# A change to a kernel

A Trainium2 kernel in Tile. Each change is traced through the code before it is run; then its result is given, and at the end why.

## The inputs

From the reference program:

~~~python
D_MODEL = 1024
BATCH = 1
SEQ = 512
DEPTH = 2
GRID_W = 64
CTX_LEN = 256
HEAD_DIM = 64
ROPE_BASE = 10000.0
NORM_EPS = 1e-6
NEG_INF = -1e30
Q_BLOCK = 128
DIFF_HEADS = 4
DIFF_WIDTH = DIFF_HEADS * 2 * HEAD_DIM
NA_HEADS = 8
NA_WIDTH = NA_HEADS * HEAD_DIM
NA_MAX_ROWS = 8
NA_COLS = 16
AB_Q_COLS = DIFF_WIDTH + NA_WIDTH
AB_IN = 3 * DIFF_WIDTH + 3 * NA_WIDTH
AB_OUT = DIFF_WIDTH + NA_WIDTH
GQA_HEADS = 16
GQA_KV_HEADS = 4
GQA_GROUP = GQA_HEADS // GQA_KV_HEADS
SWA_WINDOW = 128
C_Q_COLS = GQA_HEADS * HEAD_DIM
C_KV_COLS = GQA_KV_HEADS * HEAD_DIM
C_IN = C_Q_COLS + 2 * C_KV_COLS
FFN_HIDDEN = (8 * D_MODEL + 3 * 256 - 1) // (3 * 256) * 256
N_EVEN = (DEPTH + 1) // 2
N_ODD = DEPTH // 2
kernel_name = "hybrid_diffattn_natten_swa_prefix_trunk"
_drawn_inputs = setup_inputs
def setup_inputs(seed: int = 0) -> dict:
    key = jax.random.key(seed)
    ks = jax.random.split(key, 19)
    nrm = lambda k, shape, std: jax.random.normal(k, shape, jnp.float32) * std
    D = D_MODEL
    return {
        'x': nrm(ks[0], (BATCH, SEQ, D), 1.0),
        'c': nrm(ks[1], (BATCH, D), 1.0),
        'ctx': nrm(ks[2], (BATCH, CTX_LEN, D), 1.0),
        'c_ctx': nrm(ks[3], (D,), 1.0),
        'ada_w': nrm(ks[4], (DEPTH, D, 6 * D), 0.5 * D ** -0.5),
        'ada_b': nrm(ks[5], (DEPTH, 6 * D), 0.02),
        'norm_g': 1.0 + nrm(ks[6], (DEPTH, 2, D), 0.01),
        'w_in_ab': nrm(ks[7], (N_EVEN, D, AB_IN), D ** -0.5),
        'w_out_ab': nrm(ks[8], (N_EVEN, AB_OUT, D), AB_OUT ** -0.5),
        'diff_lambda': nrm(ks[9], (N_EVEN, 4, HEAD_DIM), 0.1),
        'diff_sub_g': 1.0 + nrm(ks[10], (N_EVEN, 2 * HEAD_DIM), 0.01),
        'na_rpb': nrm(ks[11], (N_EVEN, NA_HEADS, 2 * NA_MAX_ROWS - 1, 2 * NA_COLS - 1), 0.1),
        'w_in_c': nrm(ks[12], (N_ODD, D, C_IN), D ** -0.5),
        'w_out_c': nrm(ks[13], (N_ODD, C_Q_COLS, D), C_Q_COLS ** -0.5),
        'attn_sinks': nrm(ks[14], (N_ODD, GQA_HEADS), 0.5),
        'ffn_w1': nrm(ks[15], (DEPTH, D, FFN_HIDDEN), D ** -0.5),
        'ffn_w3': nrm(ks[16], (DEPTH, D, FFN_HIDDEN), D ** -0.5),
        'ffn_w2': nrm(ks[17], (DEPTH, FFN_HIDDEN, D), FFN_HIDDEN ** -0.5),
        'final_g': 1.0 + nrm(ks[18], (D,), 0.01),
    }
def setup_inputs(seed=0):
    import zlib
    import numpy as np
    out = dict(_drawn_inputs(seed))
    spreads = {}
    factors = {'norm_g': 8.0,
     'diff_lambda': 8.0,
     'diff_sub_g': 21.95,
     'na_rpb': 8.0,
     'attn_sinks': 8.0,
     'final_g': 32.686}
    for name, (base, spread) in spreads.items():
        noise = np.random.default_rng([zlib.crc32(name.encode()), seed]).standard_normal(out[name].shape)
        drawn = base * np.exp(spread * noise) if base else spread * noise
        out[name] = jnp.asarray(drawn.astype(out[name].dtype))
    for name, factor in factors.items():
        out[name] = (out[name] * factor).astype(out[name].dtype)
    return out
~~~

## The kernel

This version passes the check below. Parts that the changes do not touch are left out, as marked.

~~~python
from contextlib import ExitStack, nullcontext
import concourse.bass as bass
import concourse.tile as tile
from concourse import mybir
from concourse._compat import with_exitstack
from concourse.masks import make_identity
F32 = mybir.dt.float32
F32R = mybir.dt.float32r
AF = mybir.ActivationFunctionType
ALU = mybir.AluOpType
AX = mybir.AxisListType
PSUM = bass.MemoryType.PSUM
P = 128
D = 1024
KT = D // P
NX = 512
NC = 256
NT = NX + NC
# ... lines 19 to 23 left out
NEG = -1e30
GRP = 2
SWAP16 = list(range(16, 32)) + list(range(16))
def f32(ap):
    return ap.bitcast(F32)
# ... lines 29 to 56 left out
):
    nc = tc.nc
    const = ctx.enter_context(tc.tile_pool(name="const", bufs=1, reuse_waits="tile"))
    wpool = ctx.enter_context(tc.tile_pool(name="wpool", bufs=3, reuse_waits="tile"))
    hpool = ctx.enter_context(tc.tile_pool(name="hpool", bufs=1, reuse_waits="tile"))
    xpool = ctx.enter_context(tc.tile_pool(name="xpool", bufs=1, reuse_waits="tile"))
    dpool = ctx.enter_context(tc.tile_pool(name="dpool", bufs=1, space=bass.MemoryType.DRAM))
    ENG = mybir.EngineType
    by_hand = ExitStack()
    by_hand.enter_context(tc.manual_schedule(engines={ENG.PE, ENG.DVE, ENG.Activation, ENG.Pool, ENG.SP}))
    craw = const.tile([P, KT, 32], F32, name="craw")
    tables = const.tile([P, 2 * NX], F32, name="tables")
    cost, sint = tables[:, 0:NX], tables[:, NX : 2 * NX]
# ... lines 70 to 72 left out
    xr = [res_tile() for _ in range(KT)]
    c2 = [res_tile() for _ in range(KT // 2)]
    cr = [c2[k // 2][:, NC * (k % 2) : NC * (k % 2) + NC] for k in range(KT)]
    for k in range(KT):
        (nc.scalar if k in (1, 3, 5) else nc.sync).dma_start(xr[k], xT[:, k, :])
    ident = const.tile([P, P], F32, name="ident")
# ... lines 79 to 91 left out
    snk = const.tile([P, 16], F32, name="snk")
    neglam = const.tile([P, 1], F32, name="neglam")
    mod = [const.tile([P, 6, 2, KT], F32, name=f"mod{l}") for l in range(2)]
# ... lines 95 to 100 left out
        def add(self, src, kind="w", eng=None):
            self.items.append((src, kind, eng or nc.vector))
        def add_made(self, srcs, fn, small=False):
# ... lines 104 to 107 left out
            raw = self.pools["raw"]().tile([P, 1024], F32, tag="raw", name="raw")
            nc.sync.dma_start(raw if len(src.shape) == 2 else raw.rearrange("p (a n) -> p a n", a=src.shape[1]), src)
            return raw
        def request(self, upto):
            while len(self.raws) < min(upto, len(self.items)):
                src, kind, _ = self.items[len(self.raws)]
                if kind == "made":
                    self.raws.append([self.load(z) for z in src])
                    continue
                pool, tag = (self.pools["ada"], "ada") if kind == "ada" and self.pools.get("ada") else (wpool, "raw")
                raw = pool.tile([P, 1024], F32, tag=tag, name="raw")
                nc.sync.dma_start(raw, src)
                self.raws.append(raw)
# ... lines 121 to 144 left out
        def next(self, ahead=2, more=0):
            self.make(self.at + 1 + ahead)
            self.request(len(self.loaded) + more if more else min(self.at + 4, len(self.loaded) + 3))
            self.at += 1
            return self.loaded[self.at - 1]
        def part_tiles(self):
            pool = self.pools["parts"]()
            return [pool.tile([P, 1024], F32R, tag=z, name=z) for z in ("wh", "wl")]
# ... lines 153 to 158 left out
    S = Stream()
    def split(hi, lo, src, scale=1.0):
        nc.scalar.activation(hi, src, AF.Copy, scale=scale)
        return nc.vector.tensor_sub(lo, src, f32(hi))
    def split_by_dma(hi, lo, src):
        nc.scalar.activation(lo, src, AF.Copy, scale=-1.0)
        nc.gpsimd.dma_start(f32(lo), src, accum_op=ALU.add)
        nc.scalar.copy(hi, src)
    def mm3(ps, wh, wl, xh, xl, n=KT):
        for k in range(n):
            nc.tensor.matmul(ps, wh(k), xh(k), start=k == 0, stop=False)
            nc.tensor.matmul(ps, wh(k), xl(k), start=False, stop=False)
            end = nc.tensor.matmul(ps, wl(k), xh(k), start=False, stop=k == n - 1)
        return end
    def keep_busy(ps, n, after=None):
        for _ in range(n):
# ... lines 175 to 179 left out
    before = [None]
    def wo_slices(t, i):
        return [(lambda k, v=z.rearrange("p (i k m) -> p i k m", i=2, m=P)[:, i]: v[:, k, :]) for z in t]
    def wslice(t, m=P):
        v = t.rearrange("p (k m) -> p k m", m=m)
        return lambda k: v[:, k, :]
# ... lines 186 to 191 left out
        pt = psum()
# ... lines 193 to 200 left out
        for j0, nj, l, s, k0 in pieces:
# ... lines 202 to 215 left out
        nc.vector.scalar_tensor_tensor(junk, raw, 1.0, cs[0], op0=ALU.mult, op1=ALU.mult, accum_out=col[:, 0])
        nc.vector.scalar_tensor_tensor(junk, raw, 1.0, cs[1], op0=ALU.mult, op1=ALU.mult, accum_out=col[:, 1])
# ... lines 218 to 220 left out
    class PoolMap:
        def __init__(self, **tags):
            self.tags = tags
        def tile(self, shape, dtype, tag, name, **kw):
            pool, t, bufs = self.tags[tag]
            return pool.tile(shape, dtype, tag=t, name=name, bufs=bufs)
# ... lines 227 to 234 left out
    def rstd_of(ps, accs, dim, pool):
        n = accs[0].shape[-1]
        for i, a in enumerate(accs):
            nc.tensor.matmul(ps[:, 0:n], ones, a, start=i == 0, stop=i == len(accs) - 1)
        return rstd_from(ps, n, dim, pool)
    def rstd_from(ps, n, dim, pool):
        v = pool.tile([P, n], F32, tag="ns_v", name="ns_v")
        y = pool.tile([P, n], F32, tag="ns_y", name="ns_y")
        t = pool.tile([P, n], F32, tag="ns_t", name="ns_t")
        nc.scalar.activation(t, ps[:, 0:n], AF.Ln, bias=epst, scale=1.0 / dim)
        nc.vector.tensor_scalar(v, ps[:, 0:n], 1.0 / dim, EPS, op0=ALU.mult, op1=ALU.add)
        nc.scalar.activation(y, t, AF.Exp, scale=-0.5)
# ... lines 247 to 268 left out
    hx, hc = [t[:, :, 0:NX] for t in hb], [t[:, :, NX:NT] for t in hb]
    def h_make(k, h, xk, r, l, i, v, pool):
        n = h.shape[-1]
        t = pool.tile([P, n], F32, tag="ns_h", name="ns_h", bufs=2)
        b = mod[l][:, 3 * i, v, k : k + 1]
        nc.vector.scalar_tensor_tensor(t, xk, amod[l][:, i, v, k : k + 1], r, op0=ALU.mult, op1=ALU.mult)
        act = nc.scalar.activation(h[:, 0, :], t, AF.Identity, bias=b, scale=1.0)
        h_made.append((act, nc.vector.scalar_tensor_tensor(h[:, 1, :], t, b, f32(h[:, 0, :]), op0=ALU.add, op1=ALU.subtract)))
        return act
    xh = lambda k: hx[k][:, 0, :]
    xl = lambda k: hx[k][:, 1, :]
    ch = lambda k: hc[k][:, 0, :]
    cl = lambda k: hc[k][:, 1, :]
    def evac_pair(dst, col, n, src, scale):
        c = slice(col, col + n)
        for j in range(2):
            a = slice(64 * j, 64 * j + 64)
            nc.scalar.activation(dst[a, j, c], src[a, :], AF.Copy, scale=scale)
        for j in range(2):
            a, o = slice(64 * j, 64 * j + 64), slice(64 - 64 * j, 128 - 64 * j)
            nc.vector.scalar_tensor_tensor(
                dst[o, j, c], src[a, :], scale, f32(dst[a, j, c]), op0=ALU.mult, op1=ALU.subtract
            )
    def evac_whole(dst, col, n, src, scale):
        c = slice(col, col + n)
        nc.scalar.activation(dst[:, 0, c], src, AF.Copy, scale=scale)
        nc.vector.scalar_tensor_tensor(dst[:, 1, c], src, scale, f32(dst[:, 0, c]), op0=ALU.mult, op1=ALU.subtract)
    def rope_of(ps, pool, t=None):
        if t is None:
            t = pool.tile([P, NX], F32, tag="rt", name="rt", bufs=2)
        u = pool.tile([P, NX], F32, tag="ru", name="ru", bufs=1)
        nc.vector.stream_shuffle(u, ps, mask=SWAP16)
        nc.vector.tensor_mul(t, ps, cost)
        nc.gpsimd.tensor_mul(u, u, sint)
        nc.gpsimd.tensor_add(t, t, u)
        return t
    def unbroken(products):
        last = None
# ... lines 307 to 316 left out
    def values(o, terms):
        unbroken([
            lambda n=n, c=c, v=v, p=p, cols=cols: nc.tensor.matmul(
                (lambda z: z if len(p(c).shape) == 2 else z.rearrange("p (a n) -> p a n", n=P))(o[64 * c : 64 * c + 64, cols]),
                v(c), p(c), start=n == 0, stop=n == len(terms) - 1,
            )
            for n, (v, p, cols) in enumerate(terms)
            for c in (1, 0)
        ])
    def swap_halves(dst, src):
        nc.sync.dma_start(f32(dst[0:64]), f32(src[64:128]))
        nc.sync.dma_start(f32(dst[64:128]), f32(src[0:64]))
# ... lines 329 to 341 left out
    def run_steps(steps, fillers):
        prev = None
        for n, (a, b) in enumerate(steps):
            a()
            if prev:
                prev()
            prev = b
            for f in fillers[n] if n < len(fillers) else []:
                f()
        prev()
    def spread(items, n):
        out_ = [[] for _ in range(n)]
        for i, f in enumerate(items):
            out_[i * n // len(items)].append(f)
        return out_
    plain = [0, 1]
    supers = [[0, 1, 2], [3, 4, 5], [6, 7, 8], [9, 10]]
    def half(t, i):
        return t[:, 512 * i : 512 * i + 512]
    def pair_weights(l, p, pool):
        state = []
        def fn(raw):
            if raw:
                (a11, a12), (a21, a22) = ([half(z, i) for i in range(2)] for z in raw)
                sums = [pool.tile([P, 1024], F32, tag="sum", name="sum") for _ in range(2)]
# ... lines 367 to 385 left out
        hi, lo = S.part_tiles()
# ... lines 387 to 408 left out
    def pair_weights0(p):
        raws, done = [], []
# ... lines 411 to 424 left out
                hi, lo = [small_parts[0].tile([P, 512], F32R, tag=t, name=t) for t in ("wh", "wl")]
# ... lines 426 to 434 left out
        hi, lo = S.part_tiles()
# ... lines 436 to 439 left out
        hi, lo = t[:, 0:1024], t[:, 1024:2048]
# ... lines 441 to 444 left out
        hi, lo = S.part_tiles()
# ... lines 446 to 452 left out
    def weights0():
# ... lines 454 to 459 left out
        for n, sg in enumerate(supers0):
            for p in sg:
                both = pair_weights0(p) if p not in plain else None
                for i in range(2):
                    if both:
                        both((w1, w3)[i])
# ... lines 466 to 469 left out
                            else:
                                S.add(w[0, 2 * p + i])
                    if n and p == sg[0] and i == 0:
                        add2(supers0[n - 1])
        for i, j in enumerate(hidden(supers0[-1])):
            S.add_made([w2[0, j * P : (j + 1) * P, :]], (lambda raw, i=i: last_parts(raw, i)) if i else dma_parts)
# ... lines 476 to 482 stand in the diff
    ada1 = [(0, 5, k) for k in range(KT // 2, KT)] + [(1, z, k) for z in range(6) for k in range(KT)]
    ada1_load, ada_raw = list(range(len(ada1))), []
    def ada_request(pool):
        if ada1_load:
            raw = pool.tile([P, 1024], F32, tag="ada", name="raw")
            nc.sync.dma_start(raw, ada_wT[KT // 2 + ada1_load.pop(0)])
            ada_raw.append(raw)
    with ExitStack() as st:
        sps = st.enter_context(tc.tile_pool(name="a_s", bufs=2, space=PSUM, reuse_waits="tile"))
        lin = st.enter_context(tc.tile_pool(name="a_lin", bufs=2, space=PSUM, reuse_waits="tile"))
        tps = st.enter_context(tc.tile_pool(name="a_t", bufs=2, space=PSUM, reuse_waits="tile"))
        linp = lambda: lin.tile([P, NX], F32, tag="lin", name="lin")
        tp = lambda shape=(P, 512): tps.tile(list(shape), F32, tag="t", name="t")
        sp2 = lambda shape=(P, 1024): sps.tile(list(shape), F32, tag="s", name="s")
# ... lines 497 to 505 left out
        sp = st.enter_context(tc.tile_pool(name="a_stack", bufs=2, reuse_waits="tile"))
        rp = st.enter_context(tc.tile_pool(name="a_rope", bufs=1, reuse_waits="tile"))
        rbuf = rp.tile([P, 2 * NX], F32, name="rbuf")
        rt = [rbuf[:, 0:NX], rbuf[:, NX : 2 * NX]]
        def qk_tiles(u):
# ... lines 511 to 514 left out
            if u < 4:
                units[u]["k2"] = sp.tile([P, 2, NT], F32R, tag="k2", name="k2", bufs=1)
        def qk_x(u, key, ps):
            col = NC + 64 if key == "q" and u >= 4 else NC
            scale = -0.125 if key == "q" else 1.0
# ... lines 520 to 523 left out
        def qk_c(u, key, w):
            wh, wl = w
            ps = linp()
            dst = units[u][key]
# ... lines 528 to 533 left out
        with ExitStack() as s0:
            p0 = s0.enter_context(tc.tile_pool(name="p0", bufs=1, reuse_waits="tile"))
            p1 = PoolMap(ns_v=(p0, "ns_s", 2), ns_y=(p0, "ns_y", 1), ns_t=(p0, "ns_t", 1))
            S.pools["raw"] = Turns(wpool)
            pa = s0.enter_context(tc.tile_pool(name="p0_ada", bufs=5, reuse_waits="tile"))
# ... lines 539 to 546 left out
                    t = z.tile([P, 1024], F32, tag="raw" if z is wpool else "ada", name="raw")
# ... lines 548 to 551 left out
                raw = wpool.tile([P, 1024], F32, tag="raw", name="raw")
# ... lines 553 to 585 left out
                sb = p0.tile([P, NX], F32, tag="ns_t", name="ada_acc")[:, 0:256]
# ... lines 587 to 602 left out
                return [pool.tile([P, 1024], F32R, tag=t, name=t) for t in ("wh", "wl")] + [raw]
# ... lines 604 to 676 left out
            t = p0.tile([P, NX], F32, tag="ns_v", name="ns_a")
# ... lines 678 to 729 left out
            rus = [rp.tile([P, NX], F32, tag="ru", name="ru", bufs=1), p0.tile([P, NX], F32, tag="ns_s", name="ru", bufs=2)]
# ... lines 731 to 739 left out
                t = p0.tile([P, NC], F32, tag="ns_h", name="ns_h", bufs=2)
# ... lines 741 to 775 left out
            lprod = p0.tile([P, NX], F32, tag="ns_v", name="lprod")[:, 0:P].rearrange("p (a d) -> p a d", d=64)
# ... lines 777 to 785 left out
        ap = st.enter_context(tc.tile_pool(name="a_work", bufs=2, reuse_waits="tile"))
        small = lambda name, n: ap.tile([P, n], F32, tag=name, name=name, bufs=4)
        asml = st.enter_context(tc.tile_pool(name="a_small", bufs=1, reuse_waits="tile"))
# ... lines 789 to 800 left out
            def f(g):
                if g == 0:
                    d["w"] = vload()
                    vunits[u] = sp.tile([P, 6, 256], F32, tag="v", name="v")
                ps = linp().rearrange("p (t c) -> p t c", t=2)
                v_group(ps, g, d["w"])
                nc.scalar.copy(vunits[u][:, 2 * g : 2 * g + 2, :], ps)
# ... lines 808 to 838 left out
            return ap.tile([P, *n, P], F32, tag="pt", name="pt", bufs=1)
        turned = {}
# ... lines 841 to 864 left out
                def b():
                    v = vunits[u // 2]
                    if i % 2 == 0:
                        turned["d"] = pt_tile(2, 6)
                    pt = turned["d"]
                    for k0, n in ((0, 4), (4, 2)):
                        t = tp((P, 4, P))
                        for k in range(n):
                            nc.tensor.transpose(t[:, k, :], d["p"][:, (k0 + k) * P : (k0 + k + 1) * P], ident)
                        nc.scalar.copy(pt[:, i % 2, k0 : k0 + n, :], t[:, 0:n, :])
                    if i % 2 == 0:
                        return
                    o = tp()
                    for k in range(6):
                        nc.tensor.matmul(o[:, 0 : 2 * P].rearrange("p (a n) -> p a n", a=2), v[:, k, vc], pt[:, :, k, :], start=(k == 0), stop=(k == 5))
                    nc.scalar.copy(at[:, NC + (i - 1) * P : NC + (i + 1) * P], o[:, 0 : 2 * P])
# ... lines 881 to 924 left out
        nbs = [ap.tile([P, 3, 256], F32, tag=f"nb{i}", name="nb", bufs=1) for i in range(2)]
# ... lines 926 to 983 left out
                    def term(k, n, cols):
                        return (lambda c: v[:, k, hv[c]], lambda c: flat[c][:, n, :], cols)
# ... lines 986 to 1025 left out
            def f(s_, k):
                if (s_, k) == (2, 0):
                    load_rows([tables, rbuf])
                junk = rp.tile([P, NX], F32, tag="ru", name="junk", bufs=1).bitcast(mybir.dt.bfloat16)
                raw = S.next()
                if s_ < 5:
                    return ada_rows(0, s_, k, [tables, rbuf], raw, junk)
                with tc.issue_after(last_sum[0].ins):
                    ada_rows(0, s_, k, [tables, rbuf], raw, junk)
# ... lines 1035 to 1047 left out
            def f():
                if m < KT - 1:
                    raw = ap.tile([P, NT], F32, tag="p", name="ar", bufs=5)
                    nc.sync.dma_start(raw, aT_dram[m])
                    parts = [(0, COLS, NC)]
                else:
                    raw = att0[m]
                    parts = [(0, COLS - 8, NC + 64), (COLS - 8, COLS, NC)]
                for c0, c1, a in parts:
                    z = [hx[m][:, i, :].rearrange("p (r c) -> p r c", r=ROWS)[:, :, c0:c1] for i in range(2)]
                    src = raw[:, a : a + ROWS * (c1 - c0)].rearrange("p (c r) -> p r c", r=ROWS)
                    nc.scalar.copy(z[0], src)
                    nc.vector.tensor_sub(z[1], src, f32(z[0]))
                split(hc[m][:, 0, :], hc[m][:, 1, :], raw[:, 0:NC])
# ... lines 1062 to 1079 left out
        def first_part(t):
            def f():
                w = S.next()
                for m in (2 * t, 2 * t + 1):
                    wo_chunk(m, w, "x", 0)
                    wo_chunk(m, w, "c", 0)
            return f
        steps, fillers = [], []
# ... lines 1088 to 1114 left out
        held = []
# ... lines 1116 to 1142 left out
    with ExitStack() as st:
        H = NT // 2
        fp = st.enter_context(tc.tile_pool(name="f_work", bufs=1, reuse_waits="tile"))
        small_parts.append(st.enter_context(tc.tile_pool(name="f_parts", bufs=1, reuse_waits="tile")))
        spool0.append(res_tile())
        apool = st.enter_context(tc.tile_pool(name="f_ada", bufs=2, reuse_waits="tile"))
# ... lines 1149 to 1154 left out
        fpp = Turns(*[st.enter_context(tc.tile_pool(name=f"f_ps{i}", bufs=1, space=PSUM, reuse_waits="tile")) for i in range(8)])
# ... lines 1156 to 1159 left out
        q_tile = lambda: fp.tile([P, 4 * H], F32, tag="q", name="q")
# ... lines 1161 to 1168 left out
            def tile(self, shape, dtype, tag, name, **kw):
                turn = self.tags[tag]
                turn.append(turn.pop(0))
                return self.places[turn[-1]]
# ... lines 1173 to 1187 left out
        side = {}
# ... lines 1189 to 1247 left out
        def seven(c, u, first=lambda: None, late=False):
# ... lines 1249 to 1286 left out
        cols = (slice(0, NX), slice(NX, NT))
# ... lines 1288 to 1307 left out
        def down_last(js):
            w = [S.next(3 - i, 1) for i in range(4)]
            part = lambda i, m: [z[:, m * P : (m + 1) * P] for z in w[i]]
# ... lines 1311 to 1326 left out
            sums = [spool0[0][:, NC * i : NC * i + NC] for i in range(2)]
            c_sums.extend(sq_sum(cr, Carve(sums + [q[:, NC * i : NC * i + NC] for i in range(2)])))
        rows(4, h_made[-1][1])
        for n, sg in enumerate(supers0):
            for p in sg:
# ... lines 1332 to 1340 left out
                else:
                    q = q_tile()
# ... lines 1343 to 1356 left out
                    g_made[:] = [nc.scalar.copy(g[:, 0, :], q), nc.vector.tensor_sub(g[:, 1, :], q, f32(g[:, 0, :]))]
                    end = g_made[1]
                    gt[2 * p], gt[2 * p + 1] = g[:, :, 0:NT], g[:, :, NT : 2 * NT]
# ... lines 1360 to 1362 left out
        down_last(hidden(supers0[-1]))
    with ExitStack() as st:
        sps = st.enter_context(tc.tile_pool(name="g_s", bufs=2, space=PSUM, reuse_waits="tile"))
        lin = st.enter_context(tc.tile_pool(name="g_lin", bufs=1, space=PSUM, reuse_waits="tile"))
        tps = st.enter_context(tc.tile_pool(name="g_t", bufs=3, space=PSUM, reuse_waits="tile"))
        npool = st.enter_context(tc.tile_pool(name="g_norm", bufs=1, reuse_waits="tile"))
        kp = st.enter_context(tc.tile_pool(name="g_kv", bufs=1, reuse_waits="tile"))
# ... lines 1370 to 1547 stand in the diff
        )
        r = rstd_of(tp(), sq_sum([x1[k][:, halves[1]] for k in range(KT)], nmap), D, nmap)
        for k in range(KT):
            act = h_make(k, hx[k][:, :, halves[1]], x1[k][:, halves[1]], r, 1, 1, 0, nmap)
        act_tables("silu_and_others", act)
        for k in range(KT):
            nc.sync.dma_start(f32(hx[k][:, :, halves[0]]), f32(hc[k]))
    with ExitStack() as st:
        fp = st.enter_context(tc.tile_pool(name="h_work", bufs=1, reuse_waits="tile"))
        npool = PoolMap(
            ns_a0=(fp, "s", 2), ns_a1=(fp, "s", 2), ns_s=(fp, "q", 2), ns_h=(fp, "q", 2),
            ns_v=(fp, "s", 2), ns_y=(fp, "s", 2), ns_t=(fp, "s4", 1),
        )
        wmore = st.enter_context(tc.tile_pool(name="h_parts", bufs=3, reuse_waits="tile"))
        rmore = st.enter_context(tc.tile_pool(name="h_raw", bufs=1, reuse_waits="tile"))
        spool.append(st.enter_context(tc.tile_pool(name="h_sums", bufs=2, reuse_waits="tile")))
        S.pools["parts"] = Turns(wmore, wmore, wmore, wpool, wpool, wpool)
        S.pools["raw"] = Turns(rmore, wpool, wpool, wpool)
        fpp = Turns(*[st.enter_context(tc.tile_pool(name=f"h_ps{i}", bufs=1, space=PSUM, reuse_waits="tile")) for i in range(8)])
        fps = lambda: fpp().tile([P, NX], F32, tag="f", name="f")
        H = NX // 2
        g_tile = lambda: fp.tile([P, 2, 2 * NX], F32R, tag="g", name="g", bufs=3)
        sums = {}
        def token_sums():
# ... lines 1572 to 1579 left out
            for k, t in enumerate(full):
# ... lines 1581 to 1589 left out
                for i, (na, nb) in enumerate((("t1", "t2"), ("t3", "t4"))):
                    if i:
                        both = fp.tile([P, 2, 2, H], F32R, tag=f"ts{k}", name="ts")
# ... lines 1593 to 1624 left out
        def seven():
            def product(name, part, ps=None):
                ps = fps()[:, 0:H] if ps is None else ps
                wh, wl = (wslice(z) for z in part)
# ... lines 1629 to 1643 left out
            both = fps()
            r3, r4 = both[:, 0:H], both[:, H : 2 * H]
            g2, _ = two("t2", "b22", ps=(None, r3))
# ... lines 1647 to 1687 left out
        def final_norm(i):
# ... lines 1689 to 1691 left out
            ts = []
            for k in range(KT):
                if i == 0 and k % 2 == 0:
                    fo.append(fp.tile([P, 4, H], F32, tag=f"ts{k // 2}", name="fo"))
# ... lines 1696 to 1698 left out
        def put_out(i):
            ts, r = gains[i]
# ... lines 1701 to 1729 left out
def _layout(i):
# ... lines 1731 to 1762 left out
    o["lam4"] = np.ascontiguousarray(np.broadcast_to(g["diff_lambda"][0], (P, 4, 64)))
    o["sinks"] = np.ascontiguousarray(np.broadcast_to(g["attn_sinks"][0], (P, 16)))
    rpb = g["na_rpb"][0]
    tok = [np.concatenate([np.arange(448, 512), np.arange(64)])] + [np.arange(64 + 128 * j, 192 + 128 * j) for j in range(3)]
    key = [np.concatenate([np.arange(128), np.arange(384, 512)])] + [np.arange(128 * j, 256 + 128 * j) for j in range(3)]
    nb = np.full((4, 4, P, 2, 256), NEG, f)
    for j in range(4):
        cq, rq = tok[j] // ROWS, tok[j] % ROWS
        ck, rk = key[j] // ROWS, key[j] % ROWS
        cs = np.clip(cq - 8, 0, COLS - 16)
        inw = (ck[None, :] >= cs[:, None]) & (ck[None, :] < cs[:, None] + 16)
        dr = np.broadcast_to(rk[None, :] - rq[:, None] + 7, inw.shape)
        dc = np.broadcast_to(ck[None, :] - cq[:, None] + 15, inw.shape)
        for h in range(8):
            nb[h // 2, j, :, h % 2, :][inw] = rpb[h][dr[inw], dc[inw]]
    o["na_bias"] = nb
    inv = f(10000.0) ** (-np.arange(16, dtype=f) / f(16))
    t = np.arange(NX)
    ar = (t // COLS).astype(f)[:, None] * inv
    ac = (t % COLS).astype(f)[:, None] * inv
    ang = np.concatenate([ar, ar, ac, ac], axis=-1).astype(f)
    cos, sin = np.cos(ang), np.sin(ang)
    sin = sin * np.where(np.arange(64) % 32 < 16, f(-1), f(1))
    tab = np.stack([np.concatenate([a.T, a.T], 0) for a in (cos, sin)]).astype(f)
    colm = tab.reshape(2, P, ROWS, COLS).transpose(0, 1, 3, 2).reshape(2, P, NX)
    o["rope"] = np.ascontiguousarray(np.stack([colm, tab]))
    a, b = np.arange(P)[:, None], np.arange(P)[None, :]
    prev = np.where(b < a, f(-NEG), f(0))
# ... lines 1791 to 1797 stand in the diff
    wc = g["w_in_c"][0]
    o["w_c"] = np.concatenate([pk(wc[:, 0:1280]), pkv(wc[:, 1280:1536])], 0)
    o["wo_c"] = pko(g["w_out_c"][0])
    o["w1"] = np.stack([pk(w) for w in g["ffn_w1"]])
    o["w3"] = np.stack([pk(w) for w in g["ffn_w3"]])
    o["w2"] = np.ascontiguousarray(g["ffn_w2"])
    return o
def kernel(**inputs):
# ... lines 1806 to 1810 left out
    for name, a in _layout(inputs).items():
        arrays[f"in_{name}_dram"] = a
        args.append(nc.dram_tensor(f"in_{name}_dram", a.shape, mybir.dt.from_np(a.dtype), kind="ExternalInput").ap())
    args.append(nc.dram_tensor("out_0_dram", (P, KT, NX), F32, kind="ExternalOutput").ap())
# ... lines 1815 to 1818 left out
    return _np.ascontiguousarray(o.transpose(2, 1, 0)).reshape(1, NX, D)
~~~

## The check

Each version is built for the chip and then run in the instruction-level simulator with its race detector on. The run must end, and the outputs must be finite and agree with the reference within bounds. A version can fail by a data race, a semaphore race, a deadlock, NaN or inf, wrong values, a read of memory that it has not written, or a refusal by the build. The simulator fills memory that was never written with NaN and refuses most reads of bytes that still belong to an earlier tile. Tile gives a tile its slot at its first write; tiles of one tag take their slots in the order in which the code first writes them, while other ready work may be reordered; a deadlock over slots is found when the kernel is built.

## Change 1, to the kernel above

~~~diff
--- before.py
+++ after.py
@@ -476,7 +476,7 @@
         for j in (8, 10):
             S.add_made([w_c[j]], lambda raw: behind(*g_made, raw[0]))
         S.add_made([w_c[11]], lambda raw: behind(*h_made[3 - KT], raw[0]))
-        for j in (9, 0, 1, 2, 3, 4, 5, 6, 7):
+        for j in (0, 9, 1, 2, 3, 4, 5, 6, 7):
             S.add(w_c[j])
     spool0, tpool, small_parts = [], [], []
     c_sums = []
@@ -1370,178 +1370,313 @@
         gp = st.enter_context(tc.tile_pool(name="g_work", bufs=2, reuse_waits="tile"))
         linp = lambda: lin.tile([P, NX], F32, tag="lin", name="lin")
         tp = lambda shape=(P, 512): tps.tile(list(shape), F32, tag="t", name="t")
-        gm = kp.tile([P, 640], F32, name="gm")
-        gm0 = kp.tile([P, 512], F32, name="gm0")
-        nc.gpsimd.dma_start(gm, gmask[:, 0:640])
-        nc.gpsimd.dma_start(gm0, gmask[:, 640:1152])
-        k1 = kp.tile([P, 4, NT], F32R, name="gk1")
-        k2 = kp.tile([P, 4, NT], F32R, name="gk2")
+        XC = NC + 2
+        gm = kp.tile([P, 2, 642], F32, name="gm")
+        gm0 = kp.tile([P, 2, 514], F32, name="gm0")
+        k1 = kp.tile([P, 2, 2, NT + 2], F32R, name="gk1")
+        k2 = kp.tile([P, 2, 2, NT + 2], F32R, name="gk2")
         v = kp.tile([P, 6, 256], F32, name="gv")
-        def q_tile(m, ps):
+        for c in range(2):
+            nc.gpsimd.dma_start(gm0[:, c], gmask[:, 642:1156])
+            nc.gpsimd.dma_start(gm[:, c], gmask[:, 0:642])
+        nc.gpsimd.memset(f32(k1[:, :, :, 0:2]), 0.0)
+        def sink(m, mask):
+            for c in range(2):
+                nc.gpsimd.tensor_copy(mask[:, c, 0:1], snk[:, 2 * m + c : 2 * m + c + 1])
+        def q_tile(m):
             qs[m] = gp.tile([P, 2, NX], F32R, tag="gq", name="gq", bufs=4)
-            evac_pair(qs[m], 0, NX, rope_of(ps, gp), -0.125)
+            return qs[m]
         def k_x(i, w):
             ps = tp()
             mm3(ps, *w, xh, xl)
-            evac_pair(k1[:, 2 * i : 2 * i + 2, :], NC, NX, rope_of(ps, gp), 1.0)
+            evac_whole(k1[:, i], XC, NX, rope_of(ps, gp), 1.0)
         def k_c(i, w):
             ps = tp()
             mm3(ps[:, 0:NC], *w, ch, cl)
-            evac_pair(k1[:, 2 * i : 2 * i + 2, :], 0, NC, ps[:, 0:NC], 1.0)
-            swap_halves(k2[:, 2 * i : 2 * i + 2, :], k1[:, 2 * i : 2 * i + 2, :])
+            evac_whole(k1[:, i], 2, NC, ps[:, 0:NC], 1.0)
+            swap_halves(k2[:, i], k1[:, i])
         def v_part(g, w):
             ps = tp((P, 2, 256))
             v_group(ps, g, w)
             nc.scalar.copy(v[:, 2 * g : 2 * g + 2, :], ps)
+        cmap = PoolMap(ns_v=(gp, "p", 5), ns_y=(gp, "p", 5), ns_t=(gp, "p", 5), ns_h=(gp, "p", 5))
+        qs = {}
         w0 = [wslice(t) for t in S.next()]
         k_x(0, w0)
-        r = rstd_of(linp(), c_sums, D, npool)
+        r = rstd_of(linp(), c_sums, D, cmap)
         for k in range(KT):
-            h_make(k, hc[k], cr[k], r, 1, 0, 1, npool)
+            h_make(k, hc[k], cr[k], r, 1, 0, 1, cmap)
         wv = [tuple(wslice(t, 256) for t in S.next(1 - i)) for i in range(2)]
         for g in (1, 2, 0):
             v_part(g, wv)
         k_c(0, w0)
+        ps = tp()
+        mm3(ps, *[wslice(t) for t in S.next()], xh, xl)
+        evac_whole(q_tile(0), 0, NX, rope_of(ps, gp), -0.125)
         w1_ = [wslice(t) for t in S.next()]
         k_x(1, w1_)
         k_c(1, w1_)
-        qs = {}
-        def q_piece(m):
-            def f():
-                wh, wl = (wslice(t) for t in S.next())
-                ps = linp() if m else tp()
-                mm3(ps, wh, wl, xh, xl)
-                q_tile(m, ps)
-            return f
+        for z in (gm0, gm):
+            sink(0, z)
         def att(m):
             if m < 4:
                 return hc[2 * m], hc[2 * m + 1]
             return [hx[m][:, i, :].rearrange("p (a n) -> p a n", a=2) for i in range(2)]
-        turned = [None]
-        def gqa_step(m, i):
-            kv = m // 2
-            lo, hi = max(i - 1, 0), min(i + 1, 3)
-            nk = (hi - lo + 1) * P
-            d = {}
-            def a():
-                q = qs[m]
-                small = lambda name: gp.tile([P, 2], F32, tag=name, name=name, bufs=4)
-                mx, rs, es = small("mx"), small("rs"), small("es")
-                pp = []
-                for c in range(2):
-                    ql = q[:, c, i * P : (i + 1) * P]
-                    s = sps.tile([P, 1024], F32, tag="s", name="s")
-                    for n, k in ((0, k1), (1, k2)):
-                        nc.tensor.matmul(s[:, 256:512], ql, k[:, kv, 0:NC], start=(n == 0), stop=(n == 1))
-                    for n, k in ((0, k1), (1, k2)):
-                        nc.tensor.matmul(s[:, 512 : 512 + nk], ql, k[:, kv, NC + lo * P : NC + lo * P + nk], start=(n == 0), stop=(n == 1))
-                    sv = s[:, 256 : 512 + nk]
-                    nc.vector.tensor_tensor_reduce(
-                        out=sv, in0=sv, in1=gm0 if i == 0 else gm[:, 0 : 256 + nk], op0=ALU.add, op1=ALU.min,
-                        scale=1.0, scalar=snk[:, 2 * m + c : 2 * m + c + 1], accum_out=mx[:, c : c + 1],
-                    )
-                    p = gp.tile([P, 640], F32, tag="p", name="p", bufs=5)
-                    nc.scalar.activation(p[:, 0 : 256 + nk], sv, AF.Exp, bias=mx[:, c : c + 1], scale=-1.0, accum_out=rs[:, c : c + 1])
-                    sk = 2 * m + c
-                    nc.scalar.activation(es[:, c : c + 1], snk[:, sk : sk + 1], AF.Exp, bias=mx[:, c : c + 1], scale=-1.0)
-                    pp.append(p)
-                nc.vector.tensor_add(rs, rs, es)
-                nc.vector.reciprocal(rs, rs)
-                for c in range(2):
-                    z = pp[c][:, 0 : 256 + nk]
-                    nc.gpsimd.tensor_scalar(z, z, rs[:, c : c + 1], 1.0, op0=ALU.mult, op1=ALU.mult)
-                d["p"] = pp
-            def b():
-                nb = 2 + hi - lo + 1
-                h = i % 2
-                if h == 0:
-                    turned[0] = gp.tile([P, 2, 10, P], F32, tag="pt", name="pt", bufs=1)
-                pt = turned[0]
-                for c in range(2):
-                    t = tp((P, 4, P))
-                    for k in range(4):
-                        nc.tensor.transpose(t[:, k, :], d["p"][c][:, k * P : (k + 1) * P], ident)
-                    if i == 0:
-                        z, t = pt[:, c, 0:6, :].rearrange("p (a b) n -> p a b n", b=3)[:, :, 0:2, :], t.rearrange("p (a b) n -> p a b n", b=2)
-                    else:
-                        z = pt[:, c, 5 * h : 5 * h + 4, :]
-                    if c:
-                        nc.vector.tensor_copy(z, t)
-                    else:
-                        nc.scalar.copy(z, t)
-                if nb == 5:
-                    t = tp((P, 4, P))
-                    for c in range(2):
-                        nc.tensor.transpose(t[:, c, :], d["p"][c][:, 4 * P : 5 * P], ident)
-                    nc.scalar.copy(pt[:, :, 5 * h + 4, :], t[:, 0:2, :])
-                if h == 0:
-                    return
-                o = tp()
-                both = slice(0, 2 * P)
-                def term(k, n, cols):
-                    return (lambda c: v[:, k, 64 * kv : 64 * kv + 64], lambda c: pt[:, c, n, :], cols)
-                values(o, [
-                    term(0, slice(0, 6, 5), both),
-                    *([term(i, 2, slice(0, P))] if i > 1 else []),
-                    term(1 + i, slice(3, 8, 4), both),
-                    term(2 + i, slice(4, 9, 4), both),
-                    *([term(3 + i, 9, slice(P, 2 * P))] if i < 3 else []),
-                    term(1, slice(1, 7, 5), both),
-                ])
-                split(*(z[:, i // 2, :] for z in att(m)), o[:, both])
-            return a, b
-        x1 = {}
-        def wo1(m, w, c0, n, k0):
-            wh, wl = wo_slices(w, m % 2)
-            ps = tp() if k0 else linp()
-            cs = slice(c0, c0 + n)
-            if k0:
-                before[0] = mm3(ps[:, 0:n], wh, wl, lambda k: hx[k0 + k][:, 0, cs], lambda k: hx[k0 + k][:, 1, cs], 4)
-            else:
-                mm3(ps.rearrange("p (a n) -> p a n", a=2), wh, wl, lambda k: att(k)[0], lambda k: att(k)[1], 4)
-            gate = mod[1][:, 2, 0, m : m + 1]
-            if k0 == 0:
-                x1[m] = xr[m]
-            nc.vector.scalar_tensor_tensor(x1[m][:, cs], ps[:, 0:n], gate, x1[m][:, cs], op0=ALU.mult, op1=ALU.add)
-        def first_part(t):
-            d = {}
-            def f(m):
-                if m % 2 == 0:
-                    d["w"] = S.next()
-                wo1(m, d["w"], 0, NX, 0)
-            return [lambda m=m: f(m) for m in (2 * t, 2 * t + 1)]
         for m in range(KT):
             S.add(wo_c[m])
         spool = []
         super_weights(1, type("", (), {"tile": lambda self, *a, **k: spool[0].tile(*a, **k)})())
-        q_piece(0)()
-        steps, fillers = [], []
-        plan = {
-            0: [q_piece(1), q_piece(2)], 1: [q_piece(3), q_piece(4)], 2: [q_piece(5)], 3: [q_piece(6)], 4: [q_piece(7)],
-            5: first_part(0), 6: first_part(1) + first_part(2), 7: first_part(3),
-        }
+        jobs, filler, turned = [], [], [None]
+        now = [0]
+        s_of, p_of, rs_of, mx_of = {}, {}, {}, {}
+        x1 = {}
+        def blocks(n):
+            i = n % 4
+            return max(i - 1, 0), min(i + 1, 3)
+        def width(n):
+            lo, hi = blocks(n)
+            return XC + (hi - lo + 1) * P
+        def score_products(n):
+            m, i = divmod(n, 4)
+            lo, hi = blocks(n)
+            side, j = divmod(m // 2, 2)
+            keys = (k2, k1) if j else (k1, k2)
+            s_of[n] = [sps.tile([P, 1024], F32, tag="s", name="s") for _ in range(2)]
+            for o, k in ((512 - XC, slice(0, XC)), (512, slice(XC + lo * P, XC + hi * P + P))):
+                for z, (a, b) in enumerate(((0, 0), (0, 1), (1, 0))):
+                    for c in range(2):
+                        r = slice(64 * c, 64 * c + 64)
+                        nc.tensor.matmul(
+                            s_of[n][c][:, o : o + k.stop - k.start], qs[m][r, a, i * P : (i + 1) * P],
+                            keys[c][r, side, b, k], start=z == 0, stop=z == 2,
+                        )
+        def masked(n):
+            m, i = divmod(n, 4)
+            rs_of[n], mx_of[n] = (gp.tile([P, 2], F32, tag=z, name=z, bufs=4) for z in ("rs", "mx"))
+            for c in range(2):
+                sv = s_of[n][c][:, 512 - XC : 512 - XC + width(n)]
+                nc.vector.tensor_tensor_reduce(
+                    out=sv, in0=sv, in1=(gm0 if i == 0 else gm)[:, c, 0 : width(n)], op0=ALU.add, op1=ALU.min,
+                    scale=1.0, scalar=snk[:, 2 * m + c : 2 * m + c + 1], accum_out=mx_of[n][:, c : c + 1],
+                )
+        def powers(n, c):
+            p = gp.tile([P, 642], F32, tag="p", name="p", bufs=5)
+            nc.scalar.activation(
+                p[:, 0 : width(n)], s_of[n][c][:, 512 - XC : 512 - XC + width(n)], AF.Exp,
+                bias=mx_of[n][:, c : c + 1], scale=-1.0, accum_out=rs_of[n][:, c : c + 1],
+            )
+            p_of[n, c] = p
+        def divided(n):
+            nc.vector.reciprocal(rs_of[n], rs_of[n])
+            for c in range(2):
+                z = p_of[n, c][:, 2 : width(n)]
+                nc.gpsimd.tensor_scalar(z, z, rs_of[n][:, c : c + 1], 1.0, op0=ALU.mult, op1=ALU.mult)
+        def turn_products(n):
+            if n % 2 == 0:
+                turned[0] = gp.tile([P, 2, 10, P], F32, tag="pt", name="pt", bufs=1)
+            ts = [tp((P, 4, P)) for _ in range(2)]
+            for c in range(2):
+                for k in range(4):
+                    nc.tensor.transpose(ts[c][:, k, :], p_of[n, c][:, 2 + k * P : 2 + (k + 1) * P], ident)
+            if width(n) > XC + 2 * P:
+                ts.append(tp((P, 4, P)))
+                for c in range(2):
+                    nc.tensor.transpose(ts[2][:, c, :], p_of[n, c][:, 2 + 4 * P : 2 + 5 * P], ident)
+            return ts
+        def turn_copy(n, ts, c, copy):
+            pt, h = turned[0], n % 2
+            if c == 2:
+                if len(ts) == 3:
+                    copy(pt[:, :, 5 * h + 4, :], ts[2][:, 0:2, :])
+            elif n % 4 == 0:
+                copy(
+                    pt[:, c, 0:6, :].rearrange("p (a b) n -> p a b n", b=3)[:, :, 0:2, :],
+                    ts[c].rearrange("p (a b) n -> p a b n", b=2),
+                )
+            else:
+                copy(pt[:, c, 5 * h : 5 * h + 4, :], ts[c])
+        def value_products(n):
+            m, i = divmod(n, 4)
+            kv, pt, o, both = m // 2, turned[0], tp(), slice(0, 2 * P)
+            def term(k, z, cols):
+                return (lambda c: v[:, k, 64 * kv : 64 * kv + 64], lambda c: pt[:, c, z, :], cols)
+            values(o, [
+                term(0, slice(0, 6, 5), both),
+                *([term(i, 2, slice(0, P))] if i > 1 else []),
+                term(1 + i, slice(3, 8, 4), both),
+                term(2 + i, slice(4, 9, 4), both),
+                *([term(3 + i, 9, slice(P, 2 * P))] if i < 3 else []),
+                term(1, slice(1, 7, 5), both),
+            ])
+            return [z[:, i // 2, :] for z in att(m)], o[:, both]
+        def to_make():
+            n = len(S.loaded)
+            S.request(n + 3)
+            raw = S.raws[n][:, :]
+            hi, lo = (wpool.tile([P, 1024], F32R, tag=z, name=z) for z in ("wh", "wl"))
+            S.loaded.append((hi, lo))
+            for i in range(2):
+                jobs.append((
+                    2, now[0] + 1, 0.8, lambda i=i: nc.scalar.copy(half(hi, i), half(raw, i)),
+                    lambda i=i: nc.vector.tensor_sub(half(lo, i), half(raw, i), f32(half(hi, i))),
+                ))
+        def q_end(m, ps):
+            t = gp.tile([P, NX], F32, tag="rt", name="rt", bufs=2)
+            nc.scalar.copy(t, ps)
+            def rope():
+                u = gp.tile([P, NX], F32, tag="ru", name="ru", bufs=1)
+                nc.vector.stream_shuffle(u, t, mask=SWAP16)
+                nc.vector.tensor_mul(t, t, cost)
+                nc.gpsimd.tensor_mul(u, u, sint)
+                nc.gpsimd.tensor_add(t, t, u)
+                q = q_tile(m)
+                jobs.append((
+                    1, now[0] + 2, 0.75, lambda: nc.scalar.activation(q[:, 0, :], t, AF.Copy, scale=-0.125),
+                    lambda: nc.vector.scalar_tensor_tensor(q[:, 1, :], t, -0.125, f32(q[:, 0, :]), op0=ALU.mult, op1=ALU.subtract),
+                ))
+            jobs.append((0, now[0] + 1, 1.43, lambda: None, rope))
+            to_make()
+        def q_products(m):
+            d = {}
+            def f(z):
+                k, part = divmod(z, 3)
+                if z == 0:
+                    d["w"], d["ps"] = [wslice(t) for t in S.next(0)], linp()
+                wh, wl = d["w"]
+                nc.tensor.matmul(d["ps"], (wl if part == 2 else wh)(k), (xl if part == 1 else xh)(k), start=z == 0, stop=z == 23)
+                if z == 23:
+                    q_end(m, d["ps"])
+            return [lambda z=z: f(z) for z in range(24)]
+        def residual(m, cs, ps):
+            gate = mod[1][:, 2, 0, m : m + 1]
+            nc.vector.scalar_tensor_tensor(x1[m][:, cs], ps, gate, x1[m][:, cs], op0=ALU.mult, op1=ALU.add)
+        wos = {}
+        def wo_products(m, second, cs, ps=None):
+            d = {}
+            def f(z):
+                k, part = divmod(z, 3)
+                key = second, m // 2
+                if z == 0:
+                    if key not in wos:
+                        wos[key] = S.next(0)
+                    x1.setdefault(m, xr[m])
+                    d["ps"] = ps() if ps else linp()
+                wh, wl = wo_slices(wos[key], m % 2)
+                if second:
+                    rhs, o = hx[4 + k][:, int(part == 1), cs], d["ps"][:, 0 : cs.stop - cs.start]
+                else:
+                    rhs, o = att(k)[int(part == 1)], d["ps"].rearrange("p (a n) -> p a n", a=2)
+                nc.tensor.matmul(o, (wl if part == 2 else wh)(k), rhs, start=z == 0, stop=z == 11)
+                if z == 11:
+                    residual(m, cs, d["ps"][:, 0 : cs.stop - cs.start])
+                    if not second and m % 2:
+                        to_make()
+            return [lambda z=z: f(z) for z in range(12)]
+        def fill(n):
+            for _ in range(n):
+                filler.pop(0)()
+        for m in range(1, 8):
+            filler += q_products(m)
+        whole = slice(0, NX)
         for m in range(8):
-            steps += [gqa_step(m, i) for i in range(4)]
-            fillers += spread(plan[m], 4)
-        run_steps(steps, fillers)
-        held = []
-        for t in range(4):
-            w = S.next(0 if t >= 2 else 2)
-            for m in (2 * t, 2 * t + 1):
-                if t == 0:
-                    wo1(m, w, 0, NX, 4)
+            filler += wo_products(m, 0, whole)
+        o0 = wo_products(0, 1, whole)
+        filler += o0[:9]
+        counts = [
+            (0, 24), (0, 14), (0, 10), (0, 11), (0, 2), (0, 11), (0, 5), (0, 14), (0, 5),
+            (0, 11), (0, 2), (0, 11), (0, 5), (0, 14), (0, 5), (0, 11), (0, 2), (0, 11),
+            (0, 4), (8, 5), (0, 4), (3, 10), (0, 2), (0, 12), (0, 4), (8, 5), (0, 4), (3, 10), (0, 2), (0, 12),
+            (0, 4), (0, 5), (0, 0), (0, 0),
+        ]
+        scalar_copy, vector_copy = nc.scalar.copy, nc.vector.tensor_copy
+        last = 4 * 8
+        by_hand = ExitStack()
+        by_hand.enter_context(tc.manual_schedule(engines={ENG.PE, ENG.DVE, ENG.Activation, ENG.Pool}))
+        to_make()
+        for n in range(last + 2):
+            now[0] = n
+            odd = n % 2
+            room, picked = 2.6 if odd else 0.9, []
+            for job in sorted(jobs, key=lambda z: z[:2]):
+                if job[1] <= n and job[2] <= room:
+                    room -= job[2]
+                    jobs.remove(job)
+                    picked.append(job)
+                    job[3]()
+            if 0 < n <= last:
+                divided(n - 1)
+            if n < last:
+                score_products(n)
+                masked(n)
+            if not odd and 4 <= n <= last:
+                dst, o = value_products(n - 4)
+            ts = None
+            if n >= 2:
+                fill(counts[n][0])
+                if n == last + 1:
+                    pass
+                ts = turn_products(n - 2)
+                if odd:
+                    turn_copy(n - 2, ts, 0, scalar_copy)
+            if n < last:
+                powers(n, 0)
+            if not odd and 4 <= n <= last:
+                nc.scalar.copy(dst[0], o)
+                nc.vector.tensor_sub(dst[1], o, f32(dst[0]))
+            if n < last:
+                powers(n, 1)
+            if ts:
+                if odd:
+                    turn_copy(n - 2, ts, 1, scalar_copy if n < last else vector_copy)
                 else:
-                    wo1(m, w, 0, 256, 4)
-                    held.append((m, w))
+                    turn_copy(n - 2, ts, 0, scalar_copy)
+                    turn_copy(n - 2, ts, 1, vector_copy)
+                turn_copy(n - 2, ts, 2, scalar_copy)
+            fill(counts[n][1])
+            for job in picked:
+                job[4]()
+            if n == last:
+                big = [sps.tile([P, 1024], F32, tag="s", name="s") for _ in range(2)]
+                place = [lambda z=z: half(big[z // 2], z % 2) for z in range(4)]
+                outs = [o0] + [wo_products(m, 1, whole if m < 2 else slice(0, 256), place[m - 1]) for m in range(1, 5)]
+                for f in outs[1][:9]:
+                    f()
+            if n % 4 == 0 and 0 < n + 4 < last:
+                sink(n // 4 + 1, gm0)
+            if n % 4 == 0 and 0 < n < last:
+                sink(n // 4, gm)
+        for m in (2, 3):
+            for f in outs[m][:9]:
+                f()
+        dst, o = value_products(last - 2)
+        nc.scalar.copy(dst[0], o)
+        nc.vector.tensor_sub(dst[1], o, f32(dst[0]))
+        for f in outs[4][:9]:
+            f()
+        for m in range(5):
+            for f in outs[m][9:]:
+                f()
+        by_hand.close()
+        assert not jobs and not filler
+        def wo1(m, w, c0, n):
+            wh, wl = wo_slices(w, m % 2)
+            ps = tp()
+            cs = slice(c0, c0 + n)
+            mm3(ps[:, 0:n], wh, wl, lambda k: hx[4 + k][:, 0, cs], lambda k: hx[4 + k][:, 1, cs], 4)
+            residual(m, cs, ps[:, 0:n])
+        wos[1, 3] = S.next(0)
+        for m in (5, 6, 7):
+            wo1(m, wos[1, m // 2], 0, 256)
+        held = [(m, wos[1, m // 2]) for m in range(2, KT)]
         halves = [slice(0, 256), slice(256, 512)]
         sums = sq_sum([x1[k][:, halves[0]] for k in range(KT)], npool)
         for m, w in held[:1]:
-            wo1(m, w, 256, 256, 4)
-        r = rstd_of(tp(), sums, D, npool)
+            wo1(m, w, 256, 256)
+        r = rstd_of(tp(), sums, D, cmap)
         for k in range(KT):
-            h_make(k, hc[k], x1[k][:, halves[0]], r, 1, 1, 0, npool)
+            h_make(k, hc[k], x1[k][:, halves[0]], r, 1, 1, 0, cmap)
         for m, w in held[1:]:
-            wo1(m, w, 256, 256, 4)
+            wo1(m, w, 256, 256)
         nmap = PoolMap(
             ns_a0=(npool, "ns_a0", 1), ns_a1=(npool, "ns_a1", 1), ns_s=(npool, "ns_s", 2), ns_h=(gp, "gq", 4),
             ns_v=(gp, "p", 5), ns_y=(gp, "p", 5), ns_t=(gp, "p", 5),
@@ -1791,7 +1926,8 @@
     nxt = np.where(b > a, f(-NEG), f(0))
     z = np.zeros((P, 256), f)
     z1 = np.zeros((P, P), f)
-    o["gmask"] = np.ascontiguousarray(np.concatenate([z, prev, z1, nxt, z, z1, nxt], 1).astype(f))
+    first = np.tile(np.array([0, -NEG], f), (P, 1))
+    o["gmask"] = np.ascontiguousarray(np.concatenate([first, z, prev, z1, nxt, first, z, z1, nxt], 1).astype(f))
     wi = g["w_in_ab"][0]
     o["w_ab"] = np.concatenate([pk(wi[:, 0:1536]), pkv(wi[:, 1536:2048]), pk(wi[:, 2048:2560]), pkv(wi[:, 2560:3072])], 0)
     o["wo_ab"] = pko(g["w_out_ab"][0])
~~~

### Trace

1. The diff in order, without judgement.
- Weight order: `w_c` entries 0 and 9 swap places.
- Tiles: `gm`, `gm0`, `k1`, `k2` get two extra leading columns. A Pool memset writes k1's columns 0:2, and `sink` writes column 0 of the masks.
- q0 and k use `evac_whole` (hi and lo planes). The weights order is 8, 10, 11, 0, 9.
- The `rstd_of` and `h_make` temporaries of the `c_sums` norm and of the first-half norm move to `gp` tag `p` through `cmap`.
- `score_products`, `masked`, `powers`, `divided` replace `a()`. PSUM tag `s` is used.
- `turn_products`, `turn_copy`, `value_products` replace `b()`. PSUM tag `t` (3 slots) and SBUF tag `pt` (1 slot) are used.
- `to_make`, `q_products`, `wo_products`, `counts`: a hand schedule of fillers and jobs.
- Tail: `outs` in two `s` tiles, `wo1` for m=5..7, `held` for m=2..7.
- `_layout`: `gmask` gains the two `first` column pairs.

2. Weight order. Does each `S.next` get the right matrix? The calls are: w0 (8), wv (10, 11), q0, w1_. The list 8, 10, 11, 0, 9 gives w_c[0] to q0 and w_c[9] to `k_x(1)`; q1..q7 follow as 1..7. The order agrees.

3. Mask widths. `gmask` is 2+256+128+128+128 = 642, then 2+256+128+128 = 514, in all 1156, and the DMAs take 0:642 and 642:1156. `width` is 258+256 = 514 for i=0 and i=3, and 258+384 = 642 for i=1, 2. Column 1 holds 1e30, whose exponential with scale -1 is 0. Column 0 becomes 0 + snk, so `accum_out` of the Exp includes the term that `es` gave before. This closes.

4. Sinks. `sink(0, ...)` fills both masks first. At n=0 `sink(1, gm0)` follows `masked(0)`; gm0 is next read at n=4, m=1. At n=4 `sink(1, gm)` follows the last gm read of m=0 (n=3) and precedes n=5. At n=24 gm0 gets m=7, and at n=28 gm does. These are right.

5. Keys. Who writes k2's columns 0:2? `swap_halves(k2[:, i], k1[:, i])` copies all 770 columns, and the memset on k1 is traced before it. For m//2 = 1, `divmod(1, 2)` gives side 0, j 1, so c=0 reads k2[0:64], which is k1[64:128], kv head 1; c=1 reads k1[64:128]. Both match. The products are hi·hi, hi·lo, lo·hi. Output columns 254:512 lie in the first bank and 512:896 in the second. The two heads' row tiles write different `s` tiles, so different banks.

6. PSUM budget. `s` 2×2 banks, `lin` 1, `t` 3 make 8. At n=4, `value_products` takes one `t` and `turn_products(2)` takes three. Does the fourth wait for ever? It needs the release of `o`, read by `nc.scalar.copy(dst[0], o)` on ACT and a subtract on DVE. Ahead of these stand `powers(n, 0)` and `masked(n)`, which need only the score products already issued on PE. No cycle arises here.

7. Filler count. Fillers are 7·24 + 8·12 + 9 = 273. The counts sum to 96 + 72 + 48 + 48 + 9 = 273 over 34 entries, which equals last + 2. The q products (168) end with n=17, and the first write of `att(4)` into hx comes at n=20. Overwriting hx is thus safe from the q reads.

8. Transposed slots. The `pt` tile has ten slots per head. For i=0 the copy fills slots 0, 1, 3, 4 (context 0, context 1, key block 0, key block 1). For i=1: slots 5, 6 context, 7, 8, 9 key blocks 0, 1, 2. For the pair i=2, 3: slots 0, 1 context, 2, 3, 4 key blocks 1, 2, 3; then h=1 fills 5, 6, 7, 8 (context and key blocks 2, 3). `turn_copy` with c=2 writes slot 9 only `if len(ts) == 3`. For i=3 `width(n)` is 514, and `514 > XC + 2 * P` = 514 is false, so slot 9 stays unwritten in this pair.

9. Which i does `value_products` see? The old `b()` reached its value terms only for h=1, so i was 1 or 3, and `term(1 + i, slice(3, 8, 4), both)` paired v[2], key block 0, with slots 3 and 7. The new call is `value_products(n - 4)` under `if not odd`, with `m, i = divmod(n, 4)` inside. At n=4 the argument is 0, so i=0. At n=6 it is 2, so i=2. The tail call is `value_products(last - 2)` = 30, again i=2. The argument is always the pair's first step, while the terms are still written for the second.

10. Trip n=4, i=0. `term(1, slice(3, 8, 4), both)` multiplies context block v[1] by key block 0's probabilities, and `term(2, slice(4, 9, 4), both)` multiplies key block 0's values by key block 1's probabilities. `term(3, 9, ...)` reads slot 9, which i=1 wrote. All bytes exist, but the sums are wrong.

11. Trip n=6, i=2. `i > 1` adds `term(2, 2, ...)`. `i < 3` is also true, so `term(5, 9, slice(P, 2 * P))` reads `pt[:, c, 9, :]`. Could an earlier write cover it? `turn_products(2)` at n=4 made a new `pt` tile (`n % 2 == 0`), and by step 8 neither i=2 (slots 0..4) nor i=3 (slots 5..8) writes slot 9 there. The bytes are those of the preceding tile in the single `pt` slot. The matmul is the moving operand's read of a never-written part of this tile.

12. Could the index be shifted elsewhere? `term` passes `k` straight to `v[:, k, ...]` and `z` straight to `pt[:, c, z, :]`; `v_part` fills v by token blocks, with context in 0 and 1. `kv` and `i // 2` come out alike for i=2 and 3, so only the terms suffer. Nothing restores the offset.

13. Remaining places. q1 onward copies PSUM to `rt` before the rope and queues the scale as a job; `q_tile` has 4 slots. The first Pool multiplication in `divided` starts at column 2, and the transposes start there too. The tail's `outs` use four halves of two `s` tiles, one bank each, after `powers(31, ...)` read the scores. No earlier fault shows; the builder of lines left out for Stream is not needed.

14. Forecast. Two faults have one cause: wrong value blocks from the first pair, and an unwritten slot 9 from the second pair of every head pair. The wrong sums are finite and would show only at the output comparison, while the read of slot 9 is certain on every schedule and is met during the run. The expected first failure is the read of memory that this tile never wrote.

Verdict before the run: it reads memory that it has not written, or goes out of bounds (chance of passing: 2 in 100).

### Result

The version read memory that it had not written, or went out of bounds.

~~~text
RuntimeError: Attempt to read data for sbuf tensor pt_10121 (id: 1021) accessed memory that's potentially conflicting with
  - pt_9993 (line 1476, id: 1006)
~~~

## Trying a fix

Steps 9 and 11 found this: `pt_10121` is the tile whose slot 9 was never written, `pt_9993` the earlier tile in the single `pt` slot. `value_products` has to derive `i` from the pair's second step; changing its `divmod` serves both callers and leaves `value_products(last - 2)` alone.

~~~diff
--- before.py
+++ after.py
@@ -1497,5 +1497,5 @@
                 copy(pt[:, c, 5 * h : 5 * h + 4, :], ts[c])
         def value_products(n):
-            m, i = divmod(n, 4)
+            m, i = divmod(n + 1, 4)
             kv, pt, o, both = m // 2, turned[0], tp(), slice(0, 2 * P)
             def term(k, z, cols):
~~~

Every argument is even, so `n + 1` stays in the same head pair and gives `i` as 1 or 3. For 3, slot 9 drops out and slots 2, 3, 4, 7, 8 meet v blocks 3, 4, 5, 4, 5; for 1, slot 9 is written. `i // 2` and `kv` stay. No tile or count changes, but one matmul term moves between pairs. A race or wrong value later in the new schedule could still have been hidden. Chance of passing: 85 in 100.

The patched version passed the check.

The run confirms the repair in the simulator; the patched version was not run on a chip. The patch cures the fault, adds no ordering and gives up no part of the change. The forecast's "one matmul term moves between pairs" is false: the slot 9 term drops out of the second pair, leaving five terms instead of six, and the first pair keeps five.

## Why change 1 failed

The rule that decides the case is the check's: the simulator refuses most reads of bytes that still belong to an earlier tile, this matmul's read of slot 9 among them. In the kernel before the change, `if h == 0: return` in `b()` protected these lines, since the terms were reached only with i = 1 or 3. A chip would be harmed too (not run): in every pair the code pairs key probabilities with the wrong `v` blocks, and in each second pair it adds stale ones.

The trace in hindsight. The forecast was right. Step 9 decided it, with step 8's slot list and step 11's unwritten slot 9.

Step 6 is false in "which need only the score products already issued on PE". `masked(4)` also reads column 0 of `gm0`, which `sink(1, gm0)` wrote on Pool at n = 0, and `powers(4, 0)` needs a `p` slot. The `p` tiles of steps 2 and 3 hold four of the five slots, so it takes the one left by steps 0 and 1, whose transposes were issued at n = 2 and 3. All of that comes earlier in the code, so no cycle arises there.

Steps 1 and 13 are false in placing all of `outs` in the two `s` tiles. The first entry, `o0`, takes its tile from `linp()`, and only the other four use the halves of the `s` tiles.

The second fault of step 10, wrong block pairing, is absent from the patched version, because the same line removes it. The passing run also shows no fault in the weights order, the sinks or the `t` slots in the simulator.

To carry over. When work that runs once for a pair of steps moves into a function called with a step number, check which step of the pair its indices were written for and which step each call passes. Then list the tile slots written for that pair against every slot the index-dependent terms read.
